# A change to a kernel

A Trainium2 kernel in raw Bass. Each change is traced through the code before it is run; then its result is given, and at the end why.

## The inputs

From the reference program:

~~~python
D_MODEL = 1024
BATCH = 1
SEQ = 512
DEPTH = 1
DEC_BATCH = 8
DEC_SEQ = 4
PAST_LEN = 2048
PAGE_SIZE = 128
HEAD_DIM = 64
D_ATT = D_MODEL
N_ATT_HEADS = D_ATT // HEAD_DIM
D_SSM = D_MODEL
N_SSM_HEADS = D_SSM // HEAD_DIM
N_SSM_GROUPS = 2
D_STATE = 128
CONV_WIDTH = 4
CONV_DIM = D_SSM + 2 * N_SSM_GROUPS * D_STATE
SSD_CHUNK = 128
D_MIX = D_ATT + D_SSM
DILATED_CONFIGS = ((128, 1), (512, 4), (2048, 16))
MAX_WINDOW = 2048
ATT_BLOCK = 128
PEER_HEADS = 8
PEER_NKEYS = 128
PEER_EXPERTS = PEER_NKEYS * PEER_NKEYS
PEER_TOPK = 16
PEER_DKEY = 256
PEER_BLOCK = 128
LN_EPS = 1e-5
RMS_EPS = 1e-5
ALPHA = (2 * DEPTH) ** 0.25
BETA = (8 * DEPTH) ** -0.25
Q_OFF = 0
K_OFF = D_ATT
V_OFF = 2 * D_ATT
Z_OFF = 3 * D_ATT
XBC_OFF = Z_OFF + D_SSM
DT_OFF = XBC_OFF + CONV_DIM
N_IN = DT_OFF + N_SSM_HEADS
kernel_name = 'hybrid_ssd_dilated_peer_step'
~~~

The reference program's inputs, by name, type and shape:

~~~text
x_prompt: float32 [1, 512, 1024]
x_sample: float32 [8, 4, 1024]
cache_k: float32 [1, 8, 2048, 16, 64]
cache_v: float32 [1, 8, 2048, 16, 64]
state_conv: float32 [1, 8, 3, 1536]
state_ssm: float32 [1, 8, 16, 64, 128]
w_in: float32 [1, 1024, 5648]
conv_w: float32 [1, 1536, 4]
conv_b: float32 [1, 1536]
dt_bias: float32 [1, 16]
a_log: float32 [1, 16]
d_skip: float32 [1, 16]
ssm_norm_g: float32 [1, 1024]
w_out: float32 [1, 2048, 1024]
ln1_g: float32 [1, 1024]
ln1_b: float32 [1, 1024]
peer_wq: float32 [1, 1024, 2048]
peer_keys: float32 [1, 2, 128, 128]
peer_u: float32 [1, 16384, 1024]
peer_v: float32 [1, 16384, 1024]
ln2_g: float32 [1, 1024]
ln2_b: float32 [1, 1024]
~~~

## The kernel

This version passes the check below. Parts that the changes do not touch are left out, as marked.

~~~python
import math
from contextlib import ExitStack
import numpy as np
import concourse.bass as bass
from concourse import mybir
F32 = mybir.dt.float32
U32 = mybir.dt.uint32
F32R = mybir.dt.float32r
I32 = mybir.dt.int32
ALU = mybir.AluOpType
ACT = mybir.ActivationFunctionType
AX = mybir.AxisListType
P = 128
D = 1024
DC = D // P
SEQ, NB, NT = 512, 8, 4
NS = NB * NT
TOK = SEQ + NS
HALF = TOK // 2
QT = SEQ // P
TILES = QT + 1
# ... lines 22 to 32 left out
PH, PK, TOPK = 8, 128, 16
# ... lines 34 to 38 left out
GRP = 4
def rows(i):
    return P if i < QT else NS
# ... lines 42 to 53 left out
def constants():
# ... lines 55 to 74 left out
    at, parts = {}, []
    n = 0
    for name, a in cols.items():
        at[name] = (n, a.shape[1])
# ... lines 79 to 81 left out
CONST_AT, CONST_TABLE, PROMPT_BIAS, SAMPLE_BIAS = constants()
# ... lines 83 to 85 left out
        self.sem, self.base, self.n = sem, 0, 0
# ... lines 87 to 98 left out
def layer(nc, t):
    ctx = ExitStack()
    with ctx:
        def sem(name):
            return ctx.enter_context(nc.semaphore(name))
        KW = 256
        overlays = []
        def overlay(at, *dims, kind=F32):
            n = len(overlays)
            with nc.sbuf_tensor(f"under{n}", [P, int(at * KW)], F32):
                with nc.sbuf_tensor(f"overlay{n}", [P, int(np.prod(dims))], kind) as tensor:
                    overlays.append((tensor, dims))
            return shaped(tensor[:, :], dims)
# ... lines 112 to 119 left out
        def cut(at, *dims):
            n = int(np.prod(dims))
            assert at * KW + n <= 206 * KW, (at, dims)
            return shaped(arena[:, int(at * KW):int(at * KW) + n], dims)
        def product(pe, out, lhs, rhs, start, stop):
            pe.matmul(out, lhs[0], rhs[0], start=start, stop=False)
            pe.matmul(out, lhs[0], rhs[1], start=False, stop=False)
            return pe.matmul(out, lhs[1], rhs[0], start=False, stop=stop)
        consts = cut(0, CONST_W)
        def const(name):
            at, w = CONST_AT[name]
# ... lines 131 to 171 left out
        bank = ctx.enter_context(nc.psum_tensor("bank", [P, 8, 512], F32))
# ... lines 173 to 196 left out
        def copy_cache(sp, side, x):
# ... lines 198 to 200 left out
            sp.dma_start(cutout(t[dst], 0), cutout(t[src], NT * D)).then_inc(copied, 16)
# ... lines 202 to 220 left out
        def act_project(act):
            for c in range(DC):
                act.wait_ge(x_in[c // 4], 16)
                act.copy(xs[0][:, c, 0:TOK], xraw[:, c]).then_inc(x_hi, 1)
            act.wait_ge(dtw_in, 32)
            act.copy(dtw[0], dtw_raw).then_inc(x_hi, 1)
            def hi(x, s, free):
                act.wait_ge(w_raw[s], x * 16 + 16)
                act.wait_ge(*free)
                act.copy(ws[0][:, s], wraw[:, s]).then_inc(w_hi, 1)
# ... lines 231 to 242 left out
        def pool_project(pool):
            pool.sem_inc(w_lo, 4)
            pool.memset(nothing, 0.0).then_inc(x_pad, 1)
            pool.wait_ge(x_pad, 1)
            for k in range(2):
                pool.tensor_copy(xs[k][:, :, TOK:], nothing.unsqueeze(1).to_broadcast([P, DC, TPAD - TOK])).then_inc(x_pad, 1)
            pool.memset(xbc[:, :, 0:3], 0.0).then_inc(zeroed, 1)
            pool.memset(dt, 0.0).then_inc(zeroed, 1)
            with pool.Fori(0, BLOCKS // 4) as x:
                for s in range(4):
                    pool.wait_ge(w_hi, x * 4 + (s + 1))
                    pool.tensor_tensor(ws[1][:, s], wraw[:, s], ws[0][:, s].bitcast(F32), ALU.subtract).then_inc(w_lo, 1)
        def dve_split_x(dve):
            for c in range(DC):
                dve.wait_ge(x_hi, c + 1)
                dve.tensor_tensor(xs[1][:, c, 0:TOK], xraw[:, c], xs[0][:, c, 0:TOK].bitcast(F32), ALU.subtract).then_inc(x_lo, 1)
            dve.wait_ge(x_hi, DC + 1)
            dve.tensor_tensor(dtw[1], dtw_raw, dtw[0].bitcast(F32), ALU.subtract).then_inc(x_lo, 1)
        def pe_project(pe):
            pe.sem_inc(feat_ready, 4)
# ... lines 263 to 290 left out
        def dve_project(dve):
            def keep(j, s, dst):
                dve.wait_ge(feat_ready, j + 5)
                dve.tensor_copy(dst.rearrange("p o (h n) -> p (o h) n", h=2),
                                bank[:, 2 * (s % 2):2 * (s % 2) + 2, 0:HALF]).then_inc(feat_kept, 1)
# ... lines 296 to 308 left out
            with dve.Fori(0, VG // 2) as x:
                for n in range(2 * TILES):
                    s, i = n // TILES, n % TILES
                    dve.wait_ge(rows_ready, x * 10 + (n + 1))
                    dve.tensor_copy(vz[0:rows(i), i, bass.ds(x * 512 + s * 256, 256)], bank[0:rows(i), 4 + n % 2, 0:2 * P]).then_inc(rows_kept, 1)
        after = {}
# ... lines 315 to 373 left out
        def silu(act, f):
# ... lines 375 to 377 left out
            act.activation(xc[:, bass.ds(f, 1)].rearrange("p o n -> p (o n)"), ctmp[:, n], ACT.Silu).then_inc(silu_done, 1)
        silu_slot = [0]
        def sp_states(sp):
# ... lines 381 to 387 left out
            sp.dma_start(t["o_vs"], vz[0:NS, QT, 0:D]).then_inc(vs_stored, 16)
# ... lines 389 to 404 left out
        def pool_stage(pool):
            pool.wait_ge(rows_ready, VG * TILES)
            def pair(p, s):
                for dst, lo in ((qst, 0), (kst, 8)):
                    pool.tensor_copy(dst[:, s], qk[:, bass.ds(p + lo, 1), 0:SEQ].rearrange("p o n -> p (o n)")).then_inc(staged, 1)
# ... lines 410 to 416 left out
        def pe_attend(pe):
            pe.sem_inc(turned, 2)
            pe.sem_inc(pv_done, 2)
# ... lines 420 to 442 left out
            with pe.Fori(0, H // 4) as pp:
                us = list(units(pp))
# ... lines 445 to 459 left out
        def dve_attend(dve):
            dve.sem_inc(s_free, 2)
            dve.sem_inc(att_kept, 2)
# ... lines 463 to 479 left out
            with dve.Fori(0, H // 4) as pp:
                dve_chain.enter(pp, 16)
                us = list(units(pp))
# ... lines 483 to 488 left out
        def act_attend(act):
            act.sem_inc(exp_done, 2)
            act.sem_inc(pt_kept, 2)
# ... lines 492 to 497 left out
            def keep(n, s, r, i, u):
# ... lines 499 to 501 left out
                act.copy(ptst[:, n % 2, 0:k], bank[:, 2 + n % 2, 0:k]).then_inc(pt_kept, 1)
            with act.Fori(0, H // 4) as pp:
                us = list(units(pp))
# ... lines 505 to 509 left out
            for n in range(2 * QT):
                i, c0 = n // 2, 4 * (n % 2)
                act.wait_ge(attT_ready, n + 1)
                act.copy(mixT[:, c0:c0 + 4, i * P:(i + 1) * P], bank[:, 6 + n % 2, :].rearrange("p (c n) -> p c n", c=4)).then_inc(attT_kept, 1)
# ... lines 514 to 525 left out
        TW = HR + 4 * NT
# ... lines 527 to 549 left out
        def dve_samples(dve):
            dve.wait_ge(zeroed, 4)
            dve.wait_ge(sbias_in, 16)
            dve.sem_inc(d_biased, 1)
            dve.sem_inc(d_out, 3)
            dve.sem_inc(d_rows, 1)
            def place_q(s, b):
                dve.wait_ge(k_used, b * DC + DC)
                for r in range(2):
                    dst = qflat[s].rearrange("p (c w) -> p c w", w=72)
                    dve.tensor_copy(dst[E * r:E * r + E, :, NT * r:NT * r + NT],
                                    qk[E * r:E * r + E, 0:DC, bass.ds(b * NT + SEQ, NT)]).then_inc(qd_ready, 1)
# ... lines 562 to 604 left out
        def act_samples(act):
            act.sem_inc(d_exp, 1)
            act.sem_inc(d_kept, 1)
# ... lines 608 to 611 left out
            def keep(b):
# ... lines 613 to 615 left out
                act.copy(ptnew[0:NT], bank[0:NT, 5, 0:ROWS]).then_inc(d_kept, 1)
            act.wait_ge(ks_turned, 1)
            act.copy(ksam[0:NS].rearrange("p (b n) -> p b n", b=2), bank[0:NS, 6:8, :]).then_inc(ks_kept, 1)
            def values_of(b0, first):
                for n, (lo, hi, dst) in enumerate(((0, 3, vring[:, 0:3]), (3, 6, vring[:, 3:6]), (6, 7, vring2))):
                    if not first:
                        act.wait_ge(v_used, b0 * KB + (hi - KB))
                    act.dma_start(dst, t["cache_v"][bass.ds(b0, 1), lo:hi].rearrange("b k p n -> p (b k) n")).then_inc(v_in[n], 16)
                if not first:
                    act.wait_ge(d_pv, b0 + 1)
                act.dma_start(vnew[0:NT], t["o_vs"][bass.ds(b0 * NT, NT)]).then_inc(vnew_in, 16)
# ... lines 627 to 638 left out
        def pe_samples(pe):
            pe.sem_inc(k_used, 2 * DC)
            pe.sem_inc(d_turned, 1)
            pe.sem_inc(d_pv, 1)
            pe.sem_inc(d_back, 1)
# ... lines 644 to 672 left out
            def turn_out(b):
                pe.wait_ge(d_rows, b + 2)
                pe.wait_ge(d_out, b * 2 + 3)
                for c in range(DC):
                    lo = c * TW - 2 * NT * (c % 4)
# ... lines 678 to 870 left out
        def act_ssd_run(act):
            act.wait_ge(d_out, 3 + 2 * NB)
            for i in range(TILES):
# ... lines 874 to 883 left out
                act_ssd.count_done(i, "b_kept", act.copy(btok[0:r], bank[0:r, 2, 0:GR * N].rearrange("p (g n) -> p g n", n=N)))
# ... lines 885 to 891 left out
                act_ssd.count_done(i, "cb_kept", act.copy(cbs[0:r, :, 0:r], bank[0:r, 2, 0:GR * r].rearrange("p (g n) -> p g n", n=r)))
# ... lines 893 to 903 left out
                act_ssd.count_done(i, "zsilu", act.activation(zs[0:r], vz[0:r, i, D:2 * D], ACT.Silu))
# ... lines 905 to 916 left out
        def dve_ssd_run(dve):
            dve.wait_ge(normg_in, 16)
            dve.wait_ge(consts_in, 96)
            for i in range(TILES):
                r = rows(i)
# ... lines 922 to 927 left out
                dve_ssd.count_done(i, "wdiff", dve.tensor_tensor(wsum[0:r], bank[0:r, 3, H:2 * H], tmpa[0:r, 0], ALU.subtract))
# ... lines 929 to 988 left out
                for g in range(GR):
                    c = slice(g * 512, (g + 1) * 512)
                    dve_ssd.count_done(i, f"n{g}", dve.scalar_tensor_tensor(yo[0:r, c], yb[0:r, c], rstd[0:r, g:g + 1], normg[0:r, c], ALU.mult, ALU.mult))
        def sp_dump5(sp):
# ... lines 993 to 1005 stand in the diff
            x, residual = hpre[0:r, s], loaded()
            step(dve.scalar_tensor_tensor(x.rearrange("p (b n) -> p b n", b=2), residual.rearrange("p (b n) -> p b n", b=2), ALPHA,
                                          product, ALU.mult, ALU.add))
            lnm["sum", n] = step.base + step.n
# ... lines 1010 to 1020 left out
            step(dve.tensor_scalar(x, x, mv[0:r, s, 0:1], mv[0:r, s, 1:2], ALU.subtract, ALU.mult))
# ... lines 1022 to 1024 left out
            step(dve.tensor_tensor(dst, x, b[0:r], ALU.add))
            lnm["out", n] = step.base + step.n
        def act_root(act, n, i):
            act.wait_ge(ln_step.sem, lnm["var", n])
            act.activation(mv[0:rows(i), n % 2, 1:2], mv[0:rows(i), n % 2, 1:2], ACT.Sqrt).then_inc(ln_root, 1)
        def sp_out(sp):
            act_ssd.wait(sp, QT, "last_kept")
            for g in range(4):
                sp.dma_start(wout[:, 4 * g:4 * g + 4], t["w_out"][:, 4 * g:4 * g + 4]).then_inc(wout_in, 16)
            sp.dma_start(lng, t["ln1_g"]).then_inc(ln_in, 16)
            sp.dma_start(lnb, t["ln1_b"]).then_inc(ln_in, 16)
            for i in range(TILES):
                if i >= 2:
                    sp.wait_ge(ln_step.sem, lnm["sum", i - 2])
# ... lines 1039 to 1051 stand in the diff
                if i:
                    turn_h(pe, i - 1)
            turn_h(pe, QT)
# ... lines 1055 to 1066 stand in the diff
            for i in range(TILES):
                def loaded(i=i):
                    dve.wait_ge(xres_in[i % 2], 16 * (i // 2 + 1))
# ... lines 1070 to 1112 stand in the diff
                pe.wait_ge(s_kept, f * 2 + 2)
                for i in range(TILES):
                    mm = pe.matmul(bank[0:rows(i), 4 + 2 * (s % 2) + i // QT, (i % QT) * P:(i % QT + 1) * P],
                                   qT[:, s % 2, i * P:i * P + rows(i)], skT[:, s % 2], start=True, stop=True)
                mm.then_inc(s_ready, 1)
            with pe.Fori(0, QF // 4) as k:
                for s in range(5):
                    if s < 4:
                        query(k * 4 + s, s)
                    if s:
# ... lines 1123 to 1134 stand in the diff
            with dve.Fori(0, QF // 4) as k:
                for s in range(4):
                    f = k * 4 + s
                    dve.wait_ge(s_ready, f + 3)
                    dve.tensor_copy(sall[:, 0:QT, bass.ds(f, 1)].rearrange("p i o n -> p i (o n)"),
# ... lines 1140 to 1161 stand in the diff
            NEGBIG = -3.0e38
            fences = []
            with dve.Fori(0, TILES) as i:
                step.enter(i, PER_TILE)
                step(dve.tensor_copy(sc, sall[:, bass.ds(i, 1)].rearrange("p o f n -> p (o f) n")))
# ... lines 1167 to 1183 left out
                top16(lambda f: sc[:, f], PK, lambda f, k: sv[:, f, K8 * k:K8 * k + K8], lambda f, k: su[:, f, K8 * k:K8 * k + K8], QF)
                step.wait(dve)
                step(dve.tensor_copy(si, su))
                v = sv.rearrange("p (h s) k -> p h s k", s=2)
                step(dve.tensor_tensor(cand, v[:, :, 0].unsqueeze(3).to_broadcast([P, PH, TOPK, TOPK]),
                                       v[:, :, 1].unsqueeze(2).to_broadcast([P, PH, TOPK, TOPK]), ALU.add))
                step.wait(dve)
                flat = cand.rearrange("p h a b -> p h (a b)")
                top16(lambda f: flat[:, f], TOPK * TOPK, lambda f, k: cv[:, f, K8 * k:K8 * k + K8],
                      lambda f, k: cu[:, f, K8 * k:K8 * k + K8], PH)
                step.wait(dve)
                step(dve.tensor_scalar(ca, cu, 4, None, ALU.logical_shift_right))
                step(dve.tensor_scalar(cb_, cu, 15, None, ALU.bitwise_and))
                step.wait(dve)
                step(dve.tensor_copy(caf[:, 0], ca))
                step(dve.tensor_copy(caf[:, 1], cb_))
                step(dve.tensor_tensor(cv2, cv, cv[:, :, 0:1].to_broadcast([P, PH, TOPK]), ALU.subtract))
# ... lines 1201 to 1203 left out
                iv = si.rearrange("p (h s) k -> p h s k", s=2)
                for side in range(2):
                    step(dve.tensor_tensor(hot, caf[:, side].unsqueeze(3).to_broadcast([P, PH, TOPK, TOPK]),
                                           const("iota")[:, 0:TOPK].unsqueeze(1).unsqueeze(1).to_broadcast([P, PH, TOPK, TOPK]), ALU.is_equal))
                    step.wait(dve)
                    step(dve.tensor_tensor(hot, hot, iv[:, :, side].unsqueeze(2).to_broadcast([P, PH, TOPK, TOPK]), ALU.mult))
                    step.wait(dve)
                    step(dve.tensor_reduce(chosen[:, side].rearrange("p (h k) -> p h k", k=TOPK), hot, AX.X, ALU.add))
                    step.wait(dve)
                dve.wait_ge(gate_exp, i + 1)
                step(dve.tensor_reduce(hsum, cv2, AX.X, ALU.add))
                step.wait(dve)
                step(dve.reciprocal(hrec, hsum))
                step.wait(dve)
                step(dve.tensor_tensor(chosen[:, 2].rearrange("p (h k) -> p h k", k=TOPK), cv2,
                                       hrec.unsqueeze(2).to_broadcast([P, PH, TOPK]), ALU.mult))
                step.wait(dve)
            step.leave(TILES)
        AHEAD = 12
# ... lines 1223 to 1235 stand in the diff
        GROUPS = PK // GRP
        def sp_up(sp):
            for s in range(4):
# ... lines 1239 to 1255 stand in the diff
                    keep(x * 4 + s, s, x)
            def keep_slab(n, s):
                sp.wait_ge(g_kept, n * GS + (GS + 2))
                sp.dma_start(t["gate"][bass.ds(n, 1)].rearrange("s p a n -> p (s a) n"), slab[s]).then_inc(slab_stored[s], 16)
            def last_rows(n, more=True):
                for s in range(4):
                    if more:
                        fetch(n * 4 + (EARLY + s + 4), s)
# ... lines 1264 to 1266 left out
            with sp.Fori(0, (SLABS - 3) // 2) as x:
                for s in range(2):
                    keep_slab(x * 2 + s, s)
                    last_rows(x * 2 + (s + 1))
            for n in range(SLABS - 3, SLABS):
                keep_slab(n, n % 2)
# ... lines 1273 to 1300 stand in the diff
                act.wait_ge(ch_turned, i + 2)
                act.copy(slotT[:, :, bass.ds(i * P, P)], bank[:, 6, 0:3 * P].rearrange("p (j n) -> p j n", j=3)).then_inc(ch_kept, 1)
            def last_rows(n, sl, more=True):
                for s in range(4):
# ... lines 1305 to 1311 stand in the diff
                                 bank[:, 4 + par, :].rearrange("p (n a) -> p n a", a=P)).then_inc(g_kept, 1)
            with act.Fori(0, (SLABS - 1) // 2) as x:
                for sl in range(2):
                    act.wait_ge(slab_stored[sl], x * 16 + 16)
# ... lines 1316 to 1339 stand in the diff
                        mm = product(pe, bank[:, 2 * (s % 2) + half, 0:HALF], [w[:, s, c] for w in us],
                                     [h[:, c, half * HALF:(half + 1) * HALF] for h in hh], c == 0, c == DC - 1)
                mm.then_inc(u_done, 1)
            with pe.Fori(0, TILES) as i:
                for n in range(AHEAD):
# ... lines 1345 to 1347 left out
                for j in range(3):
                    mm = pe.transpose(bank[:, 6, j * P:(j + 1) * P], chosen[:, j], ident)
                mm.then_inc(ch_turned, 1)
            pe.wait_ge(ch_kept, TILES + 1)
            with pe.Fori(0, SLABS) as n:
                for s in range(4):
                    up(n * 4 + (EARLY + s), s)
                    for par in range(2):
# ... lines 1356 to 1358 left out
                        for j in range(4):
                            mm = pe.matmul(bank[:, 4 + par, j * P:(j + 1) * P], hot_b[:, par, j], hot_a[:, par, j], start=True, stop=True)
                        mm.then_inc(g_done, 1)
        def dve_onehots(dve):
            dve.sem_inc(weighted, 8)
            dve.wait_ge(ch_kept, TILES + 1)
            with dve.Fori(0, TOK // 8) as x:
                for par in range(2):
                    w = x * 2 + par
                    dve.wait_ge(g_done, w + 1)
                    for j in range(4):
                        at = lambda row: slotT[:, row, bass.ds(w * 4 + j, 1)]
                        dve.tensor_scalar(hot_a[:, par, j], const("iota"), at(0), None, ALU.is_equal)
                        last = dve.tensor_scalar(hot_b[:, par, j], const("iota"), at(1), at(2), ALU.is_equal, ALU.mult)
# ... lines 1373 to 1382 stand in the diff
            sem(n) for n in ("v_hi", "v_lo", "ga_hi", "ga_lo", "weighted", "vp_done", "added", "acc_zeroed"))
        def sp_rows(sp, x, par, k):
            a = x * 8 + (par * GRP + k)
            sp.wait_ge(v_lo, a + 1)
            sp.dma_start(vraw[:, k], t["peer_v"][bass.ds(a, 1)].rearrange("a p n -> p (a n)")).then_inc(vraw_in[k], 16)
        def sp_gelus(sp, x, par):
            g = x * 2 + par
            sp.wait_ge(weighted, g * GRP + 4)
            sp.dma_start(agrp[par], t["act"][bass.ds(g, 1)].rearrange("g p k n -> p (g k) n")).then_inc(a_in[par], 16)
        def sp_gates(sp, x, par):
            g = x * 2 + par
            sp.dma_start(ggrp[par].rearrange("p (s a n) -> p s (a n)", a=GRP, n=SLAB),
                         t["gate"].rearrange("s p a n -> p s (a n)")[:, :, bass.ds(g * (GRP * SLAB), GRP * SLAB)])\
                .then_inc(gate_in[par], 16)
        def sp_first_group(sp):
            sp.wait_ge(ch_kept, TILES + 1)
            for s in range(4):
                sp.wait_ge(a_stored[s], 32)
            sp_gelus(sp, 0, 0)
            for k in range(GRP):
                sp_rows(sp, 0, 0, k)
# ... lines 1404 to 1412 stand in the diff
                for k in range(GRP):
                    sp_rows(sp, x, par, k)
            group(0, 1)
            with sp.Fori(1, GROUPS // 2) as x:
# ... lines 1417 to 1419 left out
        def pool_values_lo(pool):
            pool.wait_ge(u_done, PK)
            with pool.Fori(0, PK // 8) as x:
                for j in range(8):
# ... lines 1424 to 1429 stand in the diff
                    if k == 0:
                        act.wait_ge(vp_done, x * (2 * DC) + (par * DC + DC))
                    act.wait_ge(vraw_in[k], x * 32 + (16 * par + 16))
                    act.copy(vs[0][:, j], vraw[:, k]).then_inc(v_hi, 1)
                    act.wait_ge(weighted, x * 8 + (j + 9))
                    act.copy(ga[0][:, j], prod[:, j % 2]).then_inc(ga_hi, 1)
        def pe_values(pe):
            pe.sem_inc(vp_done, 2 * DC)
            pe.wait_ge(gelu_done, PK + 2)
            pe.wait_ge(g_kept, SLABS * GS + 2)
            with pe.Fori(0, GROUPS // 2) as x:
                for par in range(2):
                    g = x * 2 + par
                    pe.wait_ge(ga_lo, g * GRP + (GRP + 2))
                    pe.wait_ge(v_lo, g * GRP + (GRP + 4))
                    for c in range(DC):
                        pe.wait_ge(added, g * DC + (c + 5))
                        for half in range(2):
                            for k in range(GRP):
                                j = par * GRP + k
                                mm = product(pe, bank[:, 2 * (c % 4) + half, 0:HALF], [v[:, j, c * P:(c + 1) * P] for v in vs],
                                             [w[:, j, half * HALF:(half + 1) * HALF] for w in ga], k == 0, k == GRP - 1)
                        mm.then_inc(vp_done, 1)
        def dve_values(dve):
            dve.sem_inc(added, 8)
            dve.sem_inc(ga_lo, 2)
            dve.wait_ge(slab_stored[0], 16 * (2 + SLABS // 2))
            dve.wait_ge(slab_stored[1], 16 * (1 + SLABS // 2))
            dve.wait_ge(u_done, PK)
            dve.memset(acc, 0.0).then_inc(acc_zeroed, 1)
            dve.wait_ge(acc_zeroed, 1)
            def weigh(g2, par, g):
                def times(k):
# ... lines 1463 to 1465 left out
                    dve.wait_ge(ga_lo, g * GRP + (k + 1))
                    dve.tensor_tensor(prod[:, k % 2].rearrange("p (s n) -> p s n", n=SLAB),
                                      agrp[par][:, k].rearrange("p (s n) -> p s n", n=SLAB),
                                      ggrp[par].rearrange("p (s a n) -> p s a n", a=GRP, n=SLAB)[:, :, k], ALU.mult).then_inc(weighted, 1)
                def low(k):
                    dve.wait_ge(ga_hi, g * GRP + (k + 1))
                    j = par * GRP + k
                    dve.tensor_tensor(ga[1][:, j], prod[:, k % 2], ga[0][:, j].bitcast(F32), ALU.subtract).then_inc(ga_lo, 1)
                times(0)
                for k in range(1, GRP):
                    times(k)
                    low(k - 1)
                low(GRP - 1)
            def add(g2, par, g):
                for c in range(DC):
# ... lines 1481 to 1483 left out
                    dve.tensor_tensor(v, v, bank[:, 2 * (c % 4):2 * (c % 4) + 2, 0:HALF], ALU.add).then_inc(added, 1)
            weigh(0, 0, 0)
            with dve.Fori(0, GROUPS // 2 - 1) as x:
# ... lines 1487 to 1490 left out
            x = GROUPS // 2 - 1
# ... lines 1492 to 1495 left out
        def sp_final(sp):
            sp.wait_ge(vp_done, (GROUPS + 2) * DC)
            sp.dma_start(lng, t["ln2_g"]).then_inc(ln2_in, 16)
            sp.dma_start(lnb, t["ln2_b"]).then_inc(ln2_in, 16)
            for i in range(TILES):
                sp.wait_ge(ln_step.sem, lnm["out", TILES + i])
                s = (TILES + i) % 2
                sp.dma_start(t["o_y"][i * P:i * P + rows(i)], xres[0:rows(i), s]).then_inc(y_stored[s], 16)
            sp.wait_ge(y_stored[1], 48)
            sp.wait_ge(y_stored[0], 32)
        def pe_final(pe):
            pe.wait_ge(added, GROUPS * DC + 8)
            for i in range(TILES):
                if i >= 2:
                    pe.wait_ge(ln_step.sem, lnm["sum", TILES + i - 2])
                for c in range(DC):
                    mm = pe.transpose(bank[0:rows(i), 2 * (i % 2) + c // 4, (c % 4) * P:(c % 4 + 1) * P], acc[:, c, i * P:i * P + rows(i)], ident)
                mm.then_inc(o_turned, 1)
        def dve_final(dve):
            dve.wait_ge(ln2_in, 32)
            for i in range(TILES):
                def loaded(i=i):
# ... lines 1518 to 1520 left out
                    return h1[0:rows(i), i]
                layer_norm(dve, TILES + i, i, xres[0:rows(i), (TILES + i) % 2], lng, lnb, bank[0:rows(i), 2 * (i % 2):2 * (i % 2) + 2, :], loaded)
# ... lines 1523 to 1526 left out
        def _(dve):
            dve.sem_inc(feat_kept, 2)
            dve.sem_inc(rows_kept, 2)
# ... lines 1530 to 1541 left out
        def _(act):
            act.sem_inc(silu_done, 1)
# ... lines 1544 to 1552 left out
            act_final(act)
        @block.gpsimd
        def _(pool):
            pool_project(pool)
            pool_stage(pool)
# ... lines 1558 to 1564 stand in the diff
            pe_project(pe)
            pe_attend(pe)
            pe_samples(pe)
            pe_ssd_run(pe)
            pe_out(pe)
# ... lines 1570 to 1587 left out
def lay_out(a):
    f = {k: np.asarray(v) for k, v in a.items()}
    tok = np.concatenate([f["x_prompt"].reshape(SEQ, D), f["x_sample"].reshape(NS, D)], 0)
    w = f["w_in"][0]
    blocks = lambda m: m.reshape(DC, P, m.shape[1] // P, P).transpose(2, 1, 0, 3)
    qkv_z = np.concatenate([w[:, 4 * D:4 * D + XF * P], w[:, 0:2 * D], w[:, 2 * D:4 * D]], 1)
    across = lambda v: np.broadcast_to(v[None, :], (P, v.shape[0]))
    perseq = lambda m, n: m.transpose(2, 0, 1).reshape(n, P, -1).transpose(1, 0, 2)
    ins = {
        "consts": CONST_TABLE,
        "x": tok,
        "xT": tok.T.reshape(DC, P, TOK).transpose(1, 0, 2),
# ... lines 1600 to 1607 left out
        "cache_v": f["cache_v"][0][:, sample_positions()].reshape(NB, KB, P, D),
        "ssm_norm_g": across(f["ssm_norm_g"][0]),
        "state_ssm": f["state_ssm"][0].transpose(0, 3, 1, 2).reshape(NB, N, D),
        "w_out": f["w_out"][0].reshape(16, P, D).transpose(1, 0, 2),
        "ln1_g": across(f["ln1_g"][0]), "ln1_b": across(f["ln1_b"][0]),
        "peer_wq": blocks(f["peer_wq"][0]), "peer_keys": f["peer_keys"][0].transpose(2, 0, 1),
        "peer_u": f["peer_u"][0].reshape(PK, PK, DC, P).transpose(0, 3, 2, 1),
        "peer_v": f["peer_v"][0].reshape(PK, PK, D),
        "ln2_g": across(f["ln2_g"][0]), "ln2_b": across(f["ln2_b"][0]),
        "cache_k": f["cache_k"][0].reshape(NB, WIN, D), "cache_vall": f["cache_v"][0].reshape(NB, WIN, D),
    }
    return {k: np.ascontiguousarray(v) for k, v in ins.items()}
OUTS = {
    "o_kT": (P, 8, TOK), "o_conv": (P, XF, 3), "o_ext": (P, XF, NB * 7), "o_v": (SEQ, D), "o_vs": (NS, D),
    "o_hp": (N, D), "o_hs": (NB, N, D),
    "o_ks": (NB, WIN, D), "o_vsall": (NB, WIN, D), "o_y": (TOK, D),
}
def kernel(**inputs):
# ... lines 1626 to 1629 left out
    t = {k: nc.dram_tensor(k, v.shape, F32, kind="ExternalInput").ap() for k, v in ins.items()}
    t.update({k: nc.dram_tensor(k, s, F32, kind="ExternalOutput").ap() for k, s in OUTS.items()})
    t["gate"] = nc.dram_tensor("gate", (TOK // SLAB, P, PK, SLAB), F32, kind="Internal").ap()
    t["act"] = nc.dram_tensor("act", (PK // GRP, P, GRP, TOK), F32, kind="Internal").ap()
    layer(nc, t)
    r = run(nc, [ins], core_ids=[0]).results[0]
    kT = r["o_kT"].transpose(2, 1, 0).reshape(TOK, H, E)
# ... lines 1637 to 1644 left out
    return (y[:SEQ].reshape(1, SEQ, D), y[SEQ:].reshape(NB, NT, D), k_prompt, v_prompt, conv_prompt, h_prompt,
            r["o_ks"].reshape(1, NB, WIN, H, E), r["o_vsall"].reshape(1, NB, WIN, H, E), conv_sample, h_sample)
~~~

## The check

Each version is built for the chip and then run in the instruction-level simulator with its race detector on. The run must end, and the outputs must be finite and agree with the reference within bounds. A version can fail by a data race, a semaphore race, a deadlock, NaN or inf, wrong values, a read of memory that it has not written, or a refusal by the build. The simulator fills memory that was never written with NaN and refuses most reads of bytes that still belong to an earlier tile.

## Change 1, to the kernel above

~~~diff
--- before.py
+++ after.py
@@ -993,13 +993,14 @@
             for s in range(2):
                 sp.wait_ge(hn_stored[s], 16 * (NB // 2))
         wout = cut(10, 16, D)
-        h1, h1T = cut(186, TILES, D), overlay(169, DC, TOK)
+        h1 = cut(186, TILES, D)
+        hh = overlay(169, DC, TOK, kind=F32R), overlay(142, DC, TOK, kind=F32R)
         xres, lng, lnb, hpre = cut(118, 2, D), cut(126, D), cut(130, D), cut(134, 2, D)
         bst6, mv = small(784, 2, 12), small(808, 2, 2)
         LN = 8
         wout_in, ln_in, xres_in = sem("wout_in"), sem("ln_in"), [sem(f"xres_in{s}") for s in range(2)]
         mixed, ln_step, ln_root = sem("mixed"), Steps(sem("ln_step")), sem("ln_root")
-        h_turned, h_keptT = sem("h_turned"), sem("h_keptT")
+        h_turned, h_hi, h_lo = sem("h_turned"), sem("h_hi"), sem("h_lo")
         lnm = {}
         def layer_norm(dve, n, i, dst, g, b, product, loaded):
             r, s, step = rows(i), n % 2, ln_step
@@ -1039,13 +1040,14 @@
                 sp.dma_start(xres[0:rows(i), i % 2], t["x"][i * P:i * P + rows(i)]).then_inc(xres_in[i % 2], 16)
                 copy_cache(sp, 1, 7 + i)
         def pe_out(pe):
-            pe.wait_ge(wout_in, 64)
             act_ssd.wait(pe, QT, "last_kept")
             for i in range(TILES):
                 if i >= 2:
                     pe.wait_ge(ln_step.sem, lnm["sum", i - 2])
                 for half in range(2):
                     for c in range(16):
+                        if i == 0 and half == 0 and c % 4 == 0:
+                            pe.wait_ge(wout_in, 4 * c + 16)
                         mm = pe.matmul(bank[0:rows(i), 2 * (i % 2) + half, :], mixT[:, c, i * P:i * P + rows(i)],
                                        wout[:, c, half * 512:(half + 1) * 512], start=(c == 0), stop=(c == 15))
                 mm.then_inc(mixed, 1)
@@ -1055,12 +1057,19 @@
         def turn_h(pe, i):
             pe.wait_ge(ln_step.sem, lnm["out", i])
             if i:
-                pe.wait_ge(h_keptT, 2 * i)
+                pe.wait_ge(h_lo, 2 * i)
             for c in range(DC):
                 mm = pe.transpose(bank[:, 4 + c // 4, (c % 4) * P:(c % 4) * P + rows(i)], h1[0:rows(i), i, c * P:(c + 1) * P],
                                   ident[0:rows(i), 0:rows(i)])
                 if c % 4 == 3:
                     mm.then_inc(h_turned, 1)
+        def turned_h(i, k):
+            return bank[:, 4 + k, :].rearrange("p (c n) -> p c n", n=P)[:, :, 0:rows(i)]
+        def low_h(dve, i):
+            for k in range(2):
+                dve.wait_ge(h_hi, 2 * i + k + 1)
+                hi, lo = (x[:, 4 * k:4 * k + 4, i * P:i * P + rows(i)] for x in hh)
+                dve.tensor_tensor(lo, turned_h(i, k), hi.bitcast(F32), ALU.subtract).then_inc(h_lo, 1)
         def dve_out(dve):
             dve.wait_ge(ln_in, 32)
             act_ssd.wait(dve, QT, "last_kept")
@@ -1070,43 +1079,57 @@
                     dve.wait_ge(mixed, i + 1)
                     return xres[0:rows(i), i % 2]
                 layer_norm(dve, i, i, h1[0:rows(i), i], lng, lnb, bank[0:rows(i), 2 * (i % 2):2 * (i % 2) + 2, :], loaded)
+                if i:
+                    low_h(dve, i - 1)
+            low_h(dve, QT)
         def act_out(act):
             for i in range(TILES):
                 act_root(act, i, i)
                 for k in range(2):
                     act.wait_ge(h_turned, 2 * i + k + 1)
-                    act.copy(h1T[:, 4 * k:4 * k + 4, i * P:i * P + rows(i)],
-                             bank[:, 4 + k, :].rearrange("p (c n) -> p c n", n=P)[:, :, 0:rows(i)]).then_inc(h_keptT, 1)
+                    act.copy(hh[0][:, 4 * k:4 * k + 4, i * P:i * P + rows(i)], turned_h(i, k)).then_inc(h_hi, 1)
         QF = 2 * PH
-        wq, qT, skT = cut(142, 4, DC, P), cut(158, 2, TOK), cut(74, 2, P)
+        qT, skT = cut(66, 2, TOK), cut(74, 2, P)
+        uraw = [overlay(at, DC, P) for at in (75, 79, 159, 163)]
+        us = overlay(84, 4, DC, P, kind=F32R), overlay(50, 4, DC, P, kind=F32R)
+        u_in, u_hi, u_lo = [sem(f"u_in{s}") for s in range(4)], sem("u_hi"), sem("u_lo")
         sall = cut(10, TILES, QF, PK)
-        wq_in, skT_in = [sem(f"wq_in{s}") for s in range(4)], sem("skT_in")
+        skT_in = sem("skT_in")
         q_ready, q_kept, s_ready, s_kept = (sem(n) for n in ("q_ready", "q_kept", "s_ready", "s_kept"))
         sall_zeroed = sem("sall_zeroed")
         def sp_query(sp):
             sp.dma_start(skT, t["peer_keys"]).then_inc(skT_in, 16)
             for s in range(4):
-                sp.dma_start(wq[:, s], t["peer_wq"][s]).then_inc(wq_in[s], 16)
+                sp.dma_start(uraw[s], t["peer_wq"][s]).then_inc(u_in[s], 16)
+            for s in range(4):
                 copy_cache(sp, 1, 12 + s)
             with sp.Fori(1, QF // 4) as k:
                 for s in range(4):
-                    sp.wait_ge(q_ready, k * 4 + (s - 3))
-                    sp.dma_start(wq[:, s], t["peer_wq"][bass.ds(k * 4 + s, 1)].rearrange("f p c n -> p (f c) n")).then_inc(wq_in[s], 16)
+                    sp.wait_ge(u_lo, k * 4 + (s - 3))
+                    sp.dma_start(uraw[s], t["peer_wq"][bass.ds(k * 4 + s, 1)].rearrange("f p c n -> p (f c) n")).then_inc(u_in[s], 16)
+        def hi_of(act, s, q):
+            act.wait_ge(u_in[s], q * 16 + 16)
+            act.copy(us[0][:, s], uraw[s]).then_inc(u_hi, 1)
         def pool_query(pool):
+            pool.sem_inc(v_lo, 4)
             pool.wait_ge(mixed, TILES)
             pool.memset(sall[:, QT], 0.0).then_inc(sall_zeroed, 1)
+            with pool.Fori(0, (QF + PK) // 4) as x:
+                for s in range(4):
+                    pool.wait_ge(u_hi, x * 4 + (s + 1))
+                    pool.tensor_tensor(us[1][:, s], uraw[s], us[0][:, s].bitcast(F32), ALU.subtract).then_inc(u_lo, 1)
         def pe_query(pe):
-            pe.wait_ge(h_keptT, 2 * TILES)
+            pe.wait_ge(h_lo, 2 * TILES)
             pe.wait_ge(skT_in, 16)
             pe.wait_ge(ln_step.sem, lnm["out", QT])
             pe.sem_inc(s_ready, 2)
             def query(f, s):
-                pe.wait_ge(wq_in[s], (f - s) * 4 + 16)
+                pe.wait_ge(u_lo, f + 1)
                 pe.wait_ge(q_kept, f + 1)
                 for half in range(2):
                     for c in range(DC):
-                        mm = pe.matmul(bank[:, 2 * (s % 2) + half, 0:HALF], wq[:, s, c], h1T[:, c, half * HALF:(half + 1) * HALF],
-                                       start=(c == 0), stop=(c == DC - 1))
+                        mm = product(pe, bank[:, 2 * (s % 2) + half, 0:HALF], [w[:, s, c] for w in us],
+                                     [h[:, c, half * HALF:(half + 1) * HALF] for h in hh], c == 0, c == DC - 1)
                 mm.then_inc(q_ready, 1)
             def score(f, s):
                 pe.wait_ge(q_kept, f + 3)
@@ -1123,12 +1146,16 @@
                         score(k * 4 + (s - 1), s - 1)
         def act_query(act):
             act.sem_inc(q_kept, 2)
+            act.wait_ge(mixed, TILES)
+            for s in range(4):
+                hi_of(act, s, 0)
             with act.Fori(0, QF // 4) as k:
                 for s in range(4):
                     f = k * 4 + s
                     act.wait_ge(q_ready, f + 1)
                     act.wait_ge(s_ready, f + 1)
                     act.copy(qT[:, s % 2].rearrange("p (h n) -> p h n", h=2), bank[:, 2 * (s % 2):2 * (s % 2) + 2, 0:HALF]).then_inc(q_kept, 1)
+                    hi_of(act, s, k + 1)
         def dve_query(dve):
             dve.sem_inc(s_kept, 4)
             dve.wait_ge(sall_zeroed, 1)
@@ -1140,22 +1167,22 @@
                                     bank[:, 4 + 2 * (s % 2), :].rearrange("p (i n) -> p i n", n=P)).then_inc(s_kept, 1)
                     dve.tensor_copy(sall[0:NS, QT, bass.ds(f, 1)].rearrange("p o n -> p (o n)"), bank[0:NS, 5 + 2 * (s % 2), 0:P]).then_inc(s_kept, 1)
         K8 = 8
-        sc, sv = cut(75, QF, PK), cut(83, QF, TOPK)
-        su = cut(84, QF, TOPK).bitcast(U32)
-        si = cut(85, QF, TOPK)
-        cand = cut(86, PH, TOPK, TOPK)
-        cv, cu, ca = cut(94, PH, TOPK), cut(94.5, PH, TOPK).bitcast(U32), cut(95, PH, TOPK).bitcast(U32)
-        caf = cut(95.5, 2, PH, TOPK)
-        cb_ = cut(96.5, PH, TOPK).bitcast(U32)
-        hot = cut(97, PH, TOPK, TOPK)
-        chosen = cut(105, 3, PH * TOPK)
-        hsum, hrec = cut(106.5, PH), cut(106.6, PH)
-        slotT = cut(161.5, 3, TILES * P)
+        sc, sv = cut(100, QF, PK), cut(108, QF, TOPK)
+        su = cut(109, QF, TOPK).bitcast(U32)
+        si = cut(110, QF, TOPK)
+        cand = cut(111, PH, TOPK, TOPK)
+        cv, cu, ca = cut(119, PH, TOPK), cut(119.5, PH, TOPK).bitcast(U32), cut(120, PH, TOPK).bitcast(U32)
+        caf = cut(120.5, 2, PH, TOPK)
+        cb_ = cut(121.5, PH, TOPK).bitcast(U32)
+        hot = cut(122, PH, TOPK, TOPK)
+        chosen = cut(130, 3, PH * TOPK)
+        hsum, hrec = cut(131.5, PH), cut(131.6, PH)
+        slotT = cut(133, 3, TILES * P)
         TOP = 12 * QF // 2
         picked, gate_exp, ch_turned, ch_kept = sem("picked"), sem("gate_exp"), sem("ch_turned"), sem("ch_kept")
         topk = Steps(sem("topk"))
         PER_TILE = 1 + 5 * QF + 2 + 5 * PH + 5 + 2 * 3 + 3
-        cv2 = cut(107, PH, TOPK)
+        cv2 = cut(132, PH, TOPK)
         def dve_topk(dve):
             step = topk
             dve.wait_ge(s_kept, 2 * QF + 4)
@@ -1223,13 +1250,10 @@
         EARLY, SLABS = AHEAD * TILES, TOK // SLAB
         assert EARLY + SLABS * GRP == PK
         slab = [cut(10, PK, SLAB), cut(26, PK, SLAB)]
-        hh = overlay(108, DC, TOK, kind=F32R), overlay(125, DC, TOK, kind=F32R)
-        uraw, us = overlay(142, 4, DC, P), (overlay(50, 4, DC, P, kind=F32R), overlay(169, 4, DC, P, kind=F32R))
         aring = cut(66, 4, TOK)
-        hot_a, hot_b = cut(75, 2, 4, P), cut(79, 2, 4, P)
-        h_hi, h_lo = sem("h_hi"), sem("h_lo")
-        u_in, a_stored = [sem(f"u_in{s}") for s in range(4)], [sem(f"a_stored{s}") for s in range(4)]
-        u_hi, u_lo, u_done, gelu_done = (sem(n) for n in ("u_hi", "u_lo", "u_done", "gelu_done"))
+        hot_a, hot_b = cut(100, 2, 4, P), cut(104, 2, 4, P)
+        a_stored = [sem(f"a_stored{s}") for s in range(4)]
+        u_done, gelu_done = sem("u_done"), sem("gelu_done")
         hot_ready, g_done, g_kept = (sem(n) for n in ("hot_ready", "g_done", "g_kept"))
         slab_stored = [sem(f"slab_stored{s}") for s in range(2)]
         GS = SLAB // 4
@@ -1239,17 +1263,14 @@
                 sp.sem_inc(a_stored[s], 16)
             for s in range(2):
                 sp.sem_inc(slab_stored[s], 16)
-            def fetch(a, s, first=False):
-                if first:
-                    sp.wait_ge(q_ready, QF)
-                else:
-                    sp.wait_ge(u_lo, a - 3)
-                sp.dma_start(uraw[:, s], t["peer_u"][bass.ds(a, 1)].rearrange("a p c n -> p (a c) n")).then_inc(u_in[s], 16)
+            def fetch(a, s):
+                sp.wait_ge(u_lo, a + (QF - 3))
+                sp.dma_start(uraw[s], t["peer_u"][bass.ds(a, 1)].rearrange("a p c n -> p (a c) n")).then_inc(u_in[s], 16)
             def keep(a, s, g):
                 sp.wait_ge(gelu_done, a + 3)
                 sp.dma_start(t["act"][bass.ds(g, 1), :, s].rearrange("g p n -> p (g n)"), aring[:, s]).then_inc(a_stored[s], 16)
             for s in range(4):
-                fetch(s, s, True)
+                fetch(s, s)
             with sp.Fori(0, EARLY // 4) as x:
                 for s in range(4):
                     fetch(x * 4 + (s + 4), s)
@@ -1273,28 +1294,20 @@
                 if n < SLABS - 1:
                     last_rows(n + 1, n + 1 < SLABS - 1)
         def act_up(act):
-            act.wait_ge(h_keptT, 2 * TILES)
             act.wait_ge(s_ready, QF + 2)
-            for c in range(DC):
-                act.copy(hh[0][:, c], h1T[:, c]).then_inc(h_hi, 1)
             act.sem_inc(ch_kept, 1)
             act.sem_inc(gelu_done, 2)
             act.sem_inc(g_kept, 2)
-            def hi(a, s, q):
-                act.wait_ge(u_in[s], q * 16 + 16)
-                act.copy(us[0][:, s], uraw[:, s]).then_inc(u_hi, 1)
             def gelu(a, s, q):
                 act.wait_ge(u_done, a + 1)
                 act.wait_ge(a_stored[s], q * 16 + 16)
                 act.activation(aring[:, s].rearrange("p (h n) -> p h n", h=2), bank[:, 2 * (s % 2):2 * (s % 2) + 2, 0:HALF],
                                ACT.Gelu).then_inc(gelu_done, 1)
-            for s in range(4):
-                hi(s, s, 0)
             with act.Fori(0, TILES) as i:
                 for n in range(AHEAD):
                     a, q = i * AHEAD + n, i * (AHEAD // 4) + n // 4
                     gelu(a, n % 4, q)
-                    hi(a + 4, n % 4, q + 1)
+                    hi_of(act, n % 4, q + (QF // 4 + 1))
                     if n == AHEAD - 3:
                         act.wait_ge(topk.sem, i * PER_TILE + after["shifted"])
                         act.activation(cv2, cv2, ACT.Exp).then_inc(gate_exp, 1)
@@ -1305,7 +1318,7 @@
                     a, q = n * 4 + (EARLY + s), n + EARLY // 4
                     gelu(a, s, q)
                     if more:
-                        hi(a + 4, s, q + 1)
+                        hi_of(act, s, q + (QF // 4 + 1))
                     for par in range(2):
                         act.wait_ge(g_done, n * GS + (2 * s + par + 3))
                         act.copy(slab[sl][:, :, 8 * s + 4 * par:8 * s + 4 * par + 4].rearrange("p a n -> p n a"),
@@ -1316,24 +1329,13 @@
                     last_rows(x * 2 + sl, sl)
             act.wait_ge(slab_stored[(SLABS - 1) % 2], 16 * (SLABS // 2 + 1))
             last_rows(SLABS - 1, (SLABS - 1) % 2, False)
-        def pool_up(pool):
-            pool.sem_inc(v_lo, 4)
-            for c in range(DC):
-                pool.wait_ge(h_hi, c + 1)
-                pool.tensor_tensor(hh[1][:, c], h1T[:, c], hh[0][:, c].bitcast(F32), ALU.subtract).then_inc(h_lo, 1)
-            pool.wait_ge(h_lo, DC)
-            with pool.Fori(0, PK // 4) as x:
-                for s in range(4):
-                    pool.wait_ge(u_hi, x * 4 + (s + 1))
-                    pool.tensor_tensor(us[1][:, s], uraw[:, s], us[0][:, s].bitcast(F32), ALU.subtract).then_inc(u_lo, 1)
         def pe_up(pe):
             pe.sem_inc(ch_turned, 1)
             pe.sem_inc(g_done, 2)
             pe.wait_ge(q_kept, QF + 2)
             pe.wait_ge(s_kept, 2 * QF + 4)
-            pe.wait_ge(h_lo, DC)
             def up(a, s):
-                pe.wait_ge(u_lo, a + 1)
+                pe.wait_ge(u_lo, a + (QF + 1))
                 pe.wait_ge(gelu_done, a + 1)
                 for half in range(2):
                     for c in range(DC):
@@ -1373,10 +1375,10 @@
                     last.then_inc(hot_ready, 1)
         acc = cut(10, DC, TOK)
         ga = overlay(27, 8, TOK, kind=F32R), overlay(44, 8, TOK, kind=F32R)
-        agrp = [cut(at, GRP, TOK) for at in (99, 61)]
-        ggrp = [cut(at, GRP * TOK) for at in (107.5, 69.5)]
-        vraw, vs = overlay(83, 4, D), (overlay(116, 8, D, kind=F32R), overlay(148, 8, D, kind=F32R))
-        prod = overlay(180, 2, TOK)
+        agrp = [cut(at, GRP, TOK) for at in (124, 93)]
+        ggrp = [cut(at, GRP * TOK) for at in (164.5, 173)]
+        vraw, vs = overlay(108, 4, D), (overlay(61, 8, D, kind=F32R), overlay(132.5, 8, D, kind=F32R))
+        prod = overlay(181.5, 2, TOK)
         a_in, gate_in = [sem(f"a_in{s}") for s in range(2)], [sem(f"gate_in{s}") for s in range(2)]
         vraw_in = [sem(f"vraw_in{s}") for s in range(4)]
         v_hi, v_lo, ga_hi, ga_lo, weighted, vp_done, added, acc_zeroed = (
@@ -1404,9 +1406,9 @@
         def sp_values(sp):
             for s in range(2):
                 sp.wait_ge(slab_stored[s], 16 * (1 + (SLABS + 1 - s) // 2))
-            sp_gates(sp, 0, 0)
             for s in range(4):
                 sp.wait_ge(a_stored[s], 16 * (GROUPS + 1))
+            sp_gates(sp, 0, 0)
             def group(x, par):
                 sp_gelus(sp, x, par)
                 sp_gates(sp, x, par)
@@ -1424,6 +1426,8 @@
                     pool.wait_ge(v_hi, x * 8 + (j + 1))
                     pool.tensor_tensor(vs[1][:, j], vraw[:, j % GRP], vs[0][:, j].bitcast(F32), ALU.subtract).then_inc(v_lo, 1)
         def act_values(act):
+            for s in range(4):
+                act.wait_ge(a_stored[s], 16 * (GROUPS + 1))
             with act.Fori(0, GROUPS // 2) as x:
                 for j in range(8):
                     par, k = j // GRP, j % GRP
@@ -1558,7 +1562,6 @@
             pool_qdiag0(pool)
             pool_ssd_run(pool)
             pool_query(pool)
-            pool_up(pool)
             pool_values_lo(pool)
         @block.tensor
         def _(pe):
~~~

### Trace

1. The diff in order.
   - Out stage: `h1T` goes; `hh` becomes two F32R overlays at 169 and 142. `h_keptT` is replaced by `h_hi` and `h_lo`. `pe_out` splits its `wout_in` wait.
   - `turn_h` waits `h_lo`, the new `low_h` runs on Vector, and `act_out` writes `hh[0]`.
   - Query: `qT` moves to 66. `uraw` becomes four overlays at 75, 79, 159, 163. `us` sits at 84 and 50. `wq` goes, and the query becomes a three-term product. Pool runs one loop over QF+PK blocks.
   - Top-k buffers move to 100–133, and `slotT` to 133.
   - Up stage: `fetch` and `up` shift by QF, and `pool_up` is removed. `hot_a` and `hot_b` move to 100 and 104.
   - Values: `agrp`, `ggrp`, `vraw`, `vs` and `prod` move; `sp_values` and `act_values` change their waits.

2. Sizes with KW=256 floats: D is 4 units. DC*TOK = 8*544 = 4352 floats = 17 units. `us` half = 4*1024 = 16 units, one `uraw` = 4 units, `qT` = 1088 floats = 4.25, `skT` = 1, `sall` = 5*16*128 = 40 units.
   Out stage: `wout` 10–74, `xres` 118–126, `lng` 126–130, `lnb` 130–134, `hpre` 134–142, `hh[1]` 142–159, `hh[0]` 169–186, `h1` 186–206. These are disjoint.

3. Does splitting the `wout_in` wait race? `sp_out` starts four DMAs on one semaphore, `wout_in`, with no wait between them. The new lines are `if i == 0 and half == 0 and c % 4 == 0:` and `pe.wait_ge(wout_in, 4 * c + 16)`. At c=0 the threshold is 16, at c=4 it is 32, at c=8 it is 48, at c=12 it is 64.
   The Trainium skill's DMA page states that two DMAs in flight sharing one semaphore can fill each other's count: each engine posts +1 independently, so 16 can be met by parts of groups 0 and 1 while group 0 is incomplete. The first matmul reads `wout[:, 0, 0:512]`, which belongs to group 0. Nothing else on the printed PE path orders these: `act_ssd.wait(pe, QT, "last_kept")` concerns the SSD stage, and `sp_out` waits on the same event before issuing the DMAs. Thus all four are issued after the point PE has reached, and are in flight together when PE waits for 16. Before the change the only threshold was 64, the total of all four, which no subset can meet.

4. Could some ordering between the four DMAs close this? The lines are `for g in range(4): sp.dma_start(wout[:, 4 * g:4 * g + 4], ...).then_inc(wout_in, 16)`. All come from the sync queue. The skill says completion is not FIFO per issuing engine, so queue order gives nothing. The printed code elsewhere splits semaphores per slot (`u_in[s]`, `xres_in[s]`, `vraw_in[k]`) and waits for totals where shared, as `ln_in, 32` does. A wait at 16 can therefore be met by different increments.

5. `hh` writers: ACT writes `hh[0]` from banks 4 and 5 and increments `h_hi`; `low_h` waits `2*i+k+1`, then reads the same PSUM bank and `hh[0]`. ACT and DVE do not overlap on bank 4+k, because the `h_hi` increment is on the copy. The next `turn_h` waits `h_lo` 2*i: for i=1 that is 2, both halves of tile 0. `low_h(dve, i-1)` follows `layer_norm(i)`. `turn_h(i-1)` needs only `out` of i-1, so no cycle forms. At the end, `low_h(QT)` needs `turn_h(QT)`, which needs `out` of QT and `h_lo` 8. `low_h(3)` gives 8. This closes.

6. Is the first `uraw` load safe? `sp_query` writes 75–83 and 159–167 after `sp_out`; `wout` ends at 74. `sp_out` ends having waited `lnm["sum", 2]`. Whether SSD tenants of 75–83 or 159–167 are finished rests on `act_ssd.wait(sp, QT, "last_kept")` at its start; the tenants' lines are left out. `skT` at 74–75 was already loaded there.
   `us[0]` at 84–100 is written by ACT after `mixed` TILES. `us[1]` at 50–66 overlaps `wout`; Pool writes it after `mixed` TILES and `u_hi`. `qT` 66–70.25 also overlaps `wout`, and ACT writes it after `q_ready`. All follow the last out matmul.

7. Counts: the query waits `u_lo` f+1, with `us` slot s. `hi_of(act, s, k+1)` follows the wait `q_ready` f+1, so PE has finished slot s. At k=3 it needs `u_in[s]` at 80, the fifth load, which is `fetch(s, s)` with `u_lo` s+13. Pool reaches 16 from the query blocks, so this closes.
   Pool runs (16+128)/4 = 36 trips. ACT supplies 4 first copies, 16 in query, 60 in the AHEAD loop, and the rest up to 144 in `last_rows`. In up, the wait `u_lo` a+17 matches. `us[1]` overwrites follow `u_hi`, which follows `u_done`. `hi_of` at a=0 uses q=0+5, threshold 96, the second peer load of slot 0: correct.

8. Top-k space: `sc` 100–108, `sv` 108–109, `cand` 111–119, `hot` 122–130, `chosen` 130–131.5, `cv2` 132–132.5, `slotT` 133–140.5. `xres`, `lng` and `lnb` from the out stage lie below, but DVE itself finished with them before top-k, and `o_y` stores belong to the final stage. `aring` 66–74.5 overlaps `qT` and `skT`; ACT waits `s_ready` QF+2, so scoring is over. `hot_a` and `hot_b` 100–108 reuse `sc` after top-k on DVE.

9. Values: `ga` 27–61, `vs[0]` 61–93, `agrp[1]` 93–101.5, `vraw` 108–124, `agrp[0]` 124–132.5, `vs[1]` 132.5–164.5, `ggrp` 164.5–181.5, `prod` 181.5–190. `vs[0]` overlaps `aring`, and `act_values` now waits for all `a_stored`. `ggrp[0]` overlaps `uraw[3]` and `hh[0]`; its load follows `a_stored`, hence gelu and the last product. `prod` to 190 overlaps `h1` tile 0 at 186–190. prod is 2*544 = 1088 floats, 4.25 units, so it actually ends at 185.75 and clears `h1`.
   Step 2's unit for TOK corrects the others likewise: `agrp` is 4*544 = 8.5 units, right as listed.

10. The one fault met is in step 3, early in the run: thresholds 16, 32 and 48 on a semaphore fed by four unordered DMAs. A detector that follows semaphores would flag the wait itself, on every schedule, before a data race on `wout` is named. The remaining printed waits close. The forecast is a semaphore race at `wout_in`.

Verdict before the run: it fails with a semaphore race (chance of passing: 10 in 100).

### Result

The version failed with a semaphore race.

~~~text
SemaphoreRace: PE (I-5705) waits for semaphore $170 wout_in >= 16, which can be met by SP (I-7870) (incremented it to 16) and also by SP (I-7873) (incremented it to 64): on hardware the wait may pass after either.
~~~

## Trying a fix

Step 3 of the trace already found this fault: PE waits on `wout_in` for 16, and the message lets that be met by SP's increment to 16 or by the one to 64, both from the four unordered group loads. Each group needs its own completion count; restoring one wait for 64 would undo the staged start.

~~~diff
--- before.py
+++ after.py
@@ -999,5 +999,5 @@
         bst6, mv = small(784, 2, 12), small(808, 2, 2)
         LN = 8
-        wout_in, ln_in, xres_in = sem("wout_in"), sem("ln_in"), [sem(f"xres_in{s}") for s in range(2)]
+        wout_in, ln_in, xres_in = [sem(f"wout_in{g}") for g in range(4)], sem("ln_in"), [sem(f"xres_in{s}") for s in range(2)]
         mixed, ln_step, ln_root = sem("mixed"), Steps(sem("ln_step")), sem("ln_root")
         h_turned, h_hi, h_lo = sem("h_turned"), sem("h_hi"), sem("h_lo")
@@ -1032,5 +1032,5 @@
             act_ssd.wait(sp, QT, "last_kept")
             for g in range(4):
-                sp.dma_start(wout[:, 4 * g:4 * g + 4], t["w_out"][:, 4 * g:4 * g + 4]).then_inc(wout_in, 16)
+                sp.dma_start(wout[:, 4 * g:4 * g + 4], t["w_out"][:, 4 * g:4 * g + 4]).then_inc(wout_in[g], 16)
             sp.dma_start(lng, t["ln1_g"]).then_inc(ln_in, 16)
             sp.dma_start(lnb, t["ln1_b"]).then_inc(ln_in, 16)
@@ -1048,5 +1048,5 @@
                     for c in range(16):
                         if i == 0 and half == 0 and c % 4 == 0:
-                            pe.wait_ge(wout_in, 4 * c + 16)
+                            pe.wait_ge(wout_in[c // 4], 16)
                         mm = pe.matmul(bank[0:rows(i), 2 * (i % 2) + half, :], mixT[:, c, i * P:i * P + rows(i)],
                                        wout[:, c, half * 512:(half + 1) * 512], start=(c == 0), stop=(c == 15))
~~~

Each of the four semaphores receives one increment of 16, so each wait is met only by the complete load of the channels that the next four matmuls read. All four waits stand before the second half and the later tiles. Three semaphores are added, while the change itself removed `h_keptT` and four `wq_in`, so the total stays below the earlier one. The remaining risk is a fault in the moved buffers, whose earlier tenants are partly left out, or a left-out use of `wout_in`. Chance of passing: 88 in 100.

The patched version passed the check.

The run confirms the cure in the simulator; the patched version was not run on a chip. One count per group orders each load before its own reads, adds no more order than needed, and keeps the staged start and the rest of the change. The printed lines show no second wait to mend: `ln_in` and `ln2_in` are shared, but waited for at 32, the total. No left-out use of `wout_in` showed up.

## Why change 1 failed

A wait for a count is sound only if it identifies the increments that meet it. This is the semaphore rule that the simulator's race detector applies, and a partial count over unordered DMAs breaks it. Before the change PE waited only for 64, the total of the four loads, which needs all of them.

A chip could be harmed too (not run): the Trainium skill's DMA page says that up to 16 engines post their increments independently, so PE could multiply by parts of `wout[:, 0:4]` that have not landed.

The trace in hindsight. The forecast was right. Steps 3 and 4 decided it, with the thresholds 16, 32, 48 and 64 correctly counted and queue order rightly ruled out.

Step 3 overstates one point: "all four are issued after the point PE has reached". SP and PE only wait for the same event, and either may pass it first. The loads can be in flight together when PE waits, which is enough for the fault.

Step 5 says "`turn_h(i-1)` needs only `out` of i-1"; for i-1 of at least 1 it also waits `h_lo` at 2*(i-1). That count comes from `low_h(i-2)`, issued earlier on Vector, so no cycle forms.

Step 9 first gives "`prod` to 190 overlaps `h1` tile 0"; 1088 floats are 4.25 units, so it ends at 185.75, as the step itself then corrects.

Step 6 rested on left-out lines for the SSD tenants of 75–83 and 159–167. The patched version keeps that layout and passed the check, which settles the doubt for the simulator only.

To carry over. When one wait for the total of several DMAs on a shared semaphore is split into waits for partial counts, check that every increment which a wait does not count is ordered after that wait, or after the increments that it counts. If it is not, only the full total identifies what has landed: wait for the total, order the DMAs, or give each group its own semaphore, which is the way that keeps both the staged waits and the loads in flight together.
